# A change to a kernel

A Trainium2 kernel in raw Bass. Each change is traced through the code before it is run; then its result is given, and at the end why.

## The inputs

From the reference program:

~~~python
D_MODEL = 1024
BATCH = 1
SEQ = 256
DEPTH = 2
N_MIXERS = 2
N_A = (DEPTH + 1) // 2
N_B = DEPTH // 2
SSM_EXPAND = 2
D_INNER = SSM_EXPAND * D_MODEL
SSM_HEAD_DIM = 64
SSM_HEADS = D_INNER // SSM_HEAD_DIM
SSM_GROUPS = 8
SSM_HPG = SSM_HEADS // SSM_GROUPS
SSM_STATE = 128
CONV_K = 4
CONV_DIM = D_INNER + 2 * SSM_GROUPS * SSM_STATE
SSM_IN_DIM = D_INNER + CONV_DIM + SSM_HEADS
NORM_GROUP = D_INNER // SSM_GROUPS
CHUNK = 128
DT_MIN = 0.001
DT_MAX = 0.1
MLA_HEADS = 16
Q_LORA = 384
KV_LORA = 256
QK_NOPE = 64
QK_ROPE = 32
V_DIM = 64
QK_DIM = QK_NOPE + QK_ROPE
MLA_IN_DIM = Q_LORA + KV_LORA + QK_ROPE
ROPE_THETA = 10000.0
Q_BLOCK = 128
D_FF = 2816
EPS = 1e-6
DEPTH_2 = 1
CHUNK_2 = 64
MLSTM_HEADS = 4
MLSTM_HD = D_MODEL // MLSTM_HEADS
MLSTM_W = MLSTM_HEADS * MLSTM_HD
DIFF_HEADS = 8
DIFF_HD = D_MODEL // (2 * DIFF_HEADS)
DIFF_W = DIFF_HEADS * 2 * DIFF_HD
RET_HEADS = 4
RET_HD = D_MODEL // RET_HEADS
RET_W = RET_HEADS * RET_HD
N_IN = sum(IN_SIZES)
def setup_inputs(seed=0):
    out = dict(first_inputs(seed))
    for name, value in second_inputs(seed + 1).items():
        if name != "x":
            out[name + "_2"] = value
    return out
def setup_inputs(seed=0):
    import zlib
    import numpy as np
    out = dict(_drawn_inputs(seed))
    spreads = {}
    factors = {'mla_q_a_norm': 6.337,
     'mla_q_norm': 6.525,
     'mla_k_norm': 6.452,
     'diff_lambda_2': 5.429,
     'diff_subln_2': 2.903}
    for name, (base, spread) in spreads.items():
        noise = np.random.default_rng([zlib.crc32(name.encode()), seed]).standard_normal(out[name].shape)
        drawn = base * np.exp(spread * noise) if base else spread * noise
        out[name] = __import__('jax').numpy.asarray(drawn.astype(out[name].dtype))
    for name, factor in factors.items():
        out[name] = (out[name] * factor).astype(out[name].dtype)
    return out
~~~

## The kernel

This version passes the check below. Parts that the changes do not touch are left out, as marked.

~~~python
import math
from contextlib import ExitStack
import numpy as np
import concourse.bass as bass
from concourse import mybir
FP32 = mybir.dt.float32
FP32R = mybir.dt.float32r
I32 = mybir.dt.int32
ALU = mybir.AluOpType
ACT = mybir.ActivationFunctionType
AX = mybir.AxisListType
P = 128
# ... lines 13 to 15 left out
KD = DM // P
# ... lines 17 to 20 left out
SLOTS = 3
BLK = 2048
# ... lines 23 to 44 left out
LINE = 512
# ... lines 46 to 50 left out
def rows_block(w, k0, nk, c0, nc):
    v = w.rearrange("(c p) n -> p c n", p=P)
    a, columns = nk // 2, slice(c0, c0 + nc) if isinstance(c0, int) else bass.ds(c0, nc)
# ... lines 54 to 66 left out
    def link(self, ins):
        self.mark(ins)
        self.wait()
def build(nc, x, positions, norm_w, ffn_w_gate, ffn_w_up, ffn_w_down, ssm_w_in, ssm_conv_w,
# ... lines 71 to 75 left out
    with ctx:
# ... lines 77 to 96 left out
        def down_block(wd, j):
            v = wd.rearrange("(c p) n -> p c n", p=P)
            return Block(BLK, [(lambda t, h=h: t[:, h * DM:(h + 1) * DM].rearrange("p (k n) -> p k n", k=1),
# ... lines 100 to 174 left out
        raw = [sb(f"raw{s}", [P, BLK], align=LINE) for s in range(SLOTS)]
        whi = [sb(f"whi{s}", [P, BLK], FP32R, align=LINE) for s in range(SLOTS)]
        wlo = [sb(f"wlo{s}", [P, BLK], FP32R, align=LINE) for s in range(SLOTS)]
        raw_loaded = [sem(f"raw_loaded{s}") for s in range(SLOTS)]
        hi_done, lo_done, block_used = sem("hi_done"), sem("lo_done"), sem("block_used")
        xs_ = sb("x_sb", [P, NT, DM])
        xn = sb("xn", [P, NT, DM])
        XT = sb("XT", [P, KD, 2, SEQ], FP32R, align=LINE)
        aT = sb("aT", [P, 2, 2 * SEQ], FP32R, align=LINE)
        aTh, aTl = aT[:, 0, :], aT[:, 1, :]
        XTh, XTl = XT[:, :, 0, :], XT[:, :, 1, :]
# ... lines 186 to 190 left out
        cols = [sb(f"cols{i}", [P, P]) for i in range(3)]
# ... lines 192 to 194 left out
        half_hi, half_lo = sem("half_block_hi"), sem("half_block_lo")
# ... lines 196 to 205 left out
        PS = ctx.enter_context(nc.psum_tensor("PS", [P, 8, 512], FP32))
# ... lines 207 to 224 left out
        F_NAMES = "gate_added gate_summed silu_done up_summed a_done ah_done al_done"
        N_NAMES = "sq_done var_done rstd_done half_done spread_done row_done t_done h_done l_done"
        S_NAMES = "scaled_done h_done l_done"
        F, S_N, S_X = sems("ffn", F_NAMES), sems("norm", N_NAMES), sems("scaled", S_NAMES)
# ... lines 229 to 232 left out
        def normed(i, k):
            return S_N["l_done"], KD * i + k + 1
# ... lines 235 to 238 left out
        def load_block(sp, b, n, it=0):
            if n >= SLOTS or not isinstance(it, int):
                sp.wait_ge(lo_done, n + 1 - SLOTS + SLOTS * it)
            for place, src in b.loads:
                sp.dma_start(place(raw[n % SLOTS]), src).then_inc(raw_loaded[n % SLOTS], 16)
        def split_hi(act, n, it=0):
            s, size = n % SLOTS, blocks[n].size
            act.wait_ge(raw_loaded[s], 32 * (n // SLOTS + 1) + 32 * it)
            if n >= SLOTS or not isinstance(it, int):
                act.wait_ge(block_used, n + 1 - SLOTS + SLOTS * it)
            act.activation(whi[s][:, 0:size], raw[s][:, 0:size], ACT.Copy).then_inc(hi_done, 1)
        def split_lo(dve, n, it=0):
            s, size = n % SLOTS, blocks[n].size
            dve.wait_ge(hi_done, n + 1 + SLOTS * it)
            dve.tensor_tensor(wlo[s][:, 0:size], raw[s][:, 0:size], whi[s][:, 0:size].bitcast(FP32),
                              ALU.subtract).then_inc(lo_done, 1)
        def wait_block(pe, n, it=0):
            pe.wait_ge(lo_done, n + 1 + SLOTS * it)
        def wait_high(pe, n, it=0):
            pe.wait_ge(hi_done, n + 1 + SLOTS * it)
# ... lines 259 to 265 left out
        def mul_rows(pe, n, it, k0, nk, width, banks, first, last, Xh=XTh, Xl=XTl, ready=None, part=None):
            s, part = n % SLOTS, part or range(nk)
            wait_high(pe, n, it)
            for k in part:
                if ready is not None:
                    pe.wait_ge(*ready(k0 + k))
                sl = slice(k * width, (k + 1) * width)
                for t in range(NT):
                    ts_ = slice(t * P, (t + 1) * P)
                    by_high(pe, banks[t], Xh[:, k0 + k, ts_], Xl[:, k0 + k, ts_], whi[s][:, sl], first and k == 0)
            wait_block(pe, n, it)
            for k in part:
                sl = slice(k * width, (k + 1) * width)
                for t in range(NT):
                    m = pe.matmul(banks[t], Xh[:, k0 + k, t * P:(t + 1) * P], wlo[s][:, sl], start=False,
# ... lines 281 to 284 left out
        def mul_out_part(pe, n, lefts, t, k, first, last, bank=lambda t, c: psD[:, 2 * t + c, :], halves=(0, 1)):
            s, (lh, ll) = n % SLOTS, lefts[k]
            for c in halves:
                sl = slice(k * DM + c * 512, k * DM + (c + 1) * 512)
                m = mm3(pe, bank(t, c), lh(t), ll(t), whi[s][:, sl], wlo[s][:, sl], first and k == 0, last and k == 1)
            return m
        def mul_out_held(pe, n, lefts, cells, hold):
            s = n % SLOTS
            wait_high(pe, n)
            for part in (cells[0:2], cells[2:4]):
                if part == cells[2:4]:
                    pe.wait_ge(*hold)
                for k in range(2):
                    for t, c in part:
                        sl = slice(k * DM + c * 512, k * DM + (c + 1) * 512)
                        by_high(pe, psD[:, 2 * t + c, :], lefts[k][0](t), lefts[k][1](t), whi[s][:, sl], k == 0)
            wait_block(pe, n)
            for k in range(2):
                for t, c in cells:
                    sl = slice(k * DM + c * 512, k * DM + (c + 1) * 512)
                    m = pe.matmul(psD[:, 2 * t + c, :], lefts[k][0](t), wlo[s][:, sl], start=False, stop=False)
            m.then_inc(block_used, 1)
        def mul_out(pe, n, it, lefts, first, last, bank=lambda t, c: psD[:, 2 * t + c, :], by_half=None,
# ... lines 308 to 320 left out
            for k in range(2):
                for t in range(NT):
                    for c in range(2):
                        sl = slice(k * DM + c * 512, k * DM + (c + 1) * 512)
                        by_high(pe, bank(t, c), lefts[k][0](t), lefts[k][1](t), whi[s][:, sl], first and k == 0)
            wait_block(pe, n, it)
            for k in range(2):
                for t in range(NT):
                    for c in range(2):
                        sl = slice(k * DM + c * 512, k * DM + (c + 1) * 512)
                        m = pe.matmul(bank(t, c), lefts[k][0](t), wlo[s][:, sl], start=False, stop=last and k == 1)
# ... lines 332 to 348 left out
        def mul_features(pe, n, bank, it=0):
            s = n % SLOTS
            wait_high(pe, n, it)
            for c in range(2):
                o = bank[:, c * SEQ:(c + 1) * SEQ]
                for k in range(KD):
                    sl = slice(k * 2 * P + c * P, k * 2 * P + (c + 1) * P)
                    pe.matmul(o, whi[s][:, sl], XTh[:, k, :], start=(k == 0), stop=False)
                    pe.matmul(o, whi[s][:, sl], XTl[:, k, :], start=False, stop=False)
                if c == 0:
                    wait_block(pe, n, it)
                for k in range(KD):
                    m = pe.matmul(o, wlo[s][:, k * 2 * P + c * P:k * 2 * P + (c + 1) * P], XTh[:, k, :], start=False,
                                  stop=(k == KD - 1))
            m.then_inc(block_used, 1)
            return m
        def high_by_both(pe, o, n, c, k):
            sl = slice(k * 2 * P + c * P, k * 2 * P + (c + 1) * P)
            return pe.matmul(o, whi[n % SLOTS][:, sl], XT[:, k, :, :].rearrange("p a n -> p (a n)"),
                             start=(k == 0), stop=False)
        def low_by_high(pe, o, n, c, k):
            sl = slice(k * 2 * P + c * P, k * 2 * P + (c + 1) * P)
            return pe.matmul(o[:, 0:SEQ], wlo[n % SLOTS][:, sl], XTh[:, k, :], start=False, stop=(k == KD - 1))
        def mul_pairs(pe, n, banks, it=0):
            pairs_high(pe, n, banks, it)
            pairs_low(pe, n, banks, it)
        def pairs_high(pe, n, banks, it=0):
            wait_high(pe, n, it)
            for c in range(2):
                for k in range(KD):
                    high_by_both(pe, banks[:, c, :], n, c, k)
        def pairs_low(pe, n, banks, it=0):
            wait_block(pe, n, it)
            for c in range(2):
                for k in range(KD):
                    m = low_by_high(pe, banks[:, c, :], n, c, k)
            m.then_inc(block_used, 1)
        def mul_first_pairs(pe, n, norm, gate, up):
            first, second = range(KD // 2), range(KD // 2, KD)
            wait_high(pe, n)
            for k in first:
                pe.wait_ge(*normed(norm, k))
                for c in range(2):
                    high_by_both(pe, gate[:, c, :], n, c, k)
            turn_x(pe, norm, 1)
            wait_block(pe, n)
            for c in range(2):
                for k in first:
                    low_by_high(pe, gate[:, c, :], n, c, k)
            wait_high(pe, n + 1)
            pe.wait_ge(*added(norm, 3))
            for c in range(2):
                for k in first:
                    high_by_both(pe, up[:, c, :], n + 1, c, k)
            for k in second:
                pe.wait_ge(*normed(norm, k))
                for c in range(2):
                    high_by_both(pe, gate[:, c, :], n, c, k)
            for c in range(2):
                for k in second:
                    m = low_by_high(pe, gate[:, c, :], n, c, k)
            m.then_inc(block_used, 1)
            spread_rstd(pe, norm, PS[:, 0, 0:SEQ])
            for c in range(2):
                for k in second:
                    high_by_both(pe, up[:, c, :], n + 1, c, k)
            wait_block(pe, n + 1)
            for c in range(2):
                for k in range(KD):
                    m = low_by_high(pe, up[:, c, :], n + 1, c, k)
            m.then_inc(block_used, 1)
        def mul_start_pairs(pe, gate, up):
            first, second = range(KD // 2), range(KD // 2, KD)
            for k in first:
                pe.wait_ge(half_hi, k // 2 + 1)
                pe.wait_ge(*normed(0, k))
                for c in range(2):
                    high_by_both(pe, gate[:, c, :], 0, c, k)
            turn_x(pe, 0, 1)
            pe.wait_ge(half_lo, 1)
            for c in range(2):
                for k in first:
                    low_by_high(pe, gate[:, c, :], 0, c, k)
            wait_high(pe, 0)
            for k in second:
# ... lines 434 to 447 stand in the diff
            for i in range(3):
                pe.transpose(ROWS_AT[i], rows[i][0:ROWS_IN[i], :], ident[0:ROWS_IN[i], 0:ROWS_IN[i]]).then_inc(s_rowt, 1)
            wait_block(pe, 1)
            for c in range(2):
                for k in range(KD):
                    m = low_by_high(pe, up[:, c, :], 1, c, k)
            m.then_inc(block_used, 1)
            pe.wait_ge(s_rowc, 4)
        def mul_first_features(pe, n, norm, banks=PS[:, 2:4, :]):
            s = n % SLOTS
            wait_high(pe, n)
            for k in range(KD):
                pe.wait_ge(*scaled(norm, k))
                for c in range(2):
                    sl = slice(k * 2 * P + c * P, k * 2 * P + (c + 1) * P)
                    o = banks[:, c, 0:SEQ]
                    pe.matmul(o, whi[s][:, sl], XTh[:, k, :], start=(k == 0), stop=False)
                    pe.matmul(o, whi[s][:, sl], XTl[:, k, :], start=False, stop=False)
            wait_block(pe, n)
            for c in range(2):
                for k in range(KD):
                    sl = slice(k * 2 * P + c * P, k * 2 * P + (c + 1) * P)
                    m = pe.matmul(banks[:, c, 0:SEQ], wlo[s][:, sl], XTh[:, k, :], start=False, stop=(k == KD - 1))
            m.then_inc(block_used, 1)
        def mul_narrow(pe, n, parts):
            s, size = n % SLOTS, blocks[n].size // KD
            wait_block(pe, n)
            for o, c0, width in parts:
                for k in range(KD):
                    sl = slice(k * size + c0, k * size + c0 + width)
                    pe.matmul(o, whi[s][:, sl], XTh[:, k, :], start=(k == 0), stop=False)
                    pe.matmul(o, whi[s][:, sl], XTl[:, k, :], start=False, stop=False)
                    m = pe.matmul(o, wlo[s][:, sl], XTh[:, k, :], start=False, stop=(k == KD - 1))
            m.then_inc(block_used, 1)
        FEATURE_BANK = (2, 1, 0, 3)
        def features(i):
            if i == 0:
                return PS[:, 2:4, 0:SEQ]
            return psD[:, FEATURE_BANK[i % 4], :].rearrange("p (c n) -> p c n", c=2)
        def halves(a):
            return [(lambda t, k=k: a[0][:, k * SEQ + t * P:k * SEQ + (t + 1) * P],
                     lambda t, k=k: a[1][:, k * SEQ + t * P:k * SEQ + (t + 1) * P]) for k in range(2)]
        A_T = (aTh, aTl)
        A_LAST = (last_hi[:, :], last_lo[:, :])
        def flat(a):
            return a[:, :, :].rearrange("p c n -> p (c n)")
        ROWS_AT = [PS[:, 7, i * P:i * P + ROWS_IN[i]] for i in range(3)]
        GATE, UP = PS[:, 6:8, :], PS[:, 4:6, :]
        UP0 = PS[:, 2:4, :]
        def ffn_pe(pe, i, norm, after):
            n0, f0 = N[f"ffn{i}"], NFF * i
            if norm:
                mul_first_pairs(pe, n0, norm, UP, UP0)
            else:
                mul_start_pairs(pe, UP, UP0)
            pairs_high(pe, n0 + 2, GATE)
            pe.wait_ge(F["gate_added"], f0 + 1)
            pairs_high(pe, n0 + 3, UP)
            pairs_low(pe, n0 + 2, GATE)
            pairs_low(pe, n0 + 3, UP)
            pe.wait_ge(F["al_done"], f0 + 1)
            mul_out(pe, n0 + 4, 0, halves(A_T), True, False)
            with pe.Fori(1, NFF - 1) as j:
                pe.wait_ge(F["gate_added"], f0 + j + 1)
                pairs_high(pe, n0 + 2, GATE, j)
                pe.wait_ge(F["up_summed"], f0 + j + 1)
                pairs_high(pe, n0 + 3, UP, j)
                pairs_low(pe, n0 + 2, GATE, j)
                pairs_low(pe, n0 + 3, UP, j)
                pe.wait_ge(F["al_done"], f0 + j + 1)
                mul_out(pe, n0 + 4, j, halves(A_T), False, False)
            pe.wait_ge(F["al_done"], f0 + NFF)
            last_product(pe, n0 + 3 * NFF - 1, halves(A_LAST), BY_TILE if after is None else BY_HALF, after)
        def ffn_act(act, i, at, norm):
            n0, f0 = N[f"ffn{i}"], NFF * i
            def silu(j):
                act.wait_ge(F["gate_summed"], f0 + j + 1)
                act.activation(flat(ff_s), flat(ff_s), ACT.Silu).then_inc(F["silu_done"], 1)
            def left_hi(j, a, free=None):
                if free is not None:
                    act.wait_ge(block_used, free)
                act.wait_ge(F["a_done"], f0 + j + 1)
                act.activation(a, flat(ff_a), ACT.Copy).then_inc(F["ah_done"], 1)
            hi_upto(act, at, n0 + 2)
            row_act(act, norm, PS[:, 0, 0:SEQ])
            if norm == 0:
                act.wait_ge(s_rowt, 4)
                for r in range(3):
                    act.activation(cols[r][:, COLS_AT[r]:ROWS_IN[r]], ROWS_AT[r][:, COLS_AT[r]:], ACT.Copy)\
# ... lines 537 to 552 left out
        def ffn_dve(dve, i, at, norm):
# ... lines 554 to 572 left out
            def left_lo(j, hi, lo):
                dve.wait_ge(F["ah_done"], f0 + j + 1)
                dve.tensor_tensor(lo, flat(ff_a), hi.bitcast(FP32), ALU.subtract).then_inc(F["al_done"], 1)
            lo_upto(dve, at, n0 + 1)
            dve.wait_ge(S_N["row_done"], ROWS_OF_RSTD[norm])
            gate_sum(0, UP, n0 + 1)
            lo_upto(dve, at, n0 + 2)
            gated(0, n0 + 2, up=UP0)
            split_lo(dve, n0 + 3)
            left_lo(0, aTh[:, :], aTl[:, :])
            split_lo(dve, n0 + 4)
            gate_sum(1, GATE, n0 + 3)
            gated(1, n0 + 4, f0 + 1)
            split_lo(dve, n0 + 5)
            with dve.Fori(1, NFF - 1) as j:
                split_lo(dve, n0 + 3, j)
                left_lo(j, aTh[:, :], aTl[:, :])
                split_lo(dve, n0 + 4, j)
                gate_sum(j + 1, GATE, n0 + 3 + 3 * j)
                gated(j + 1, n0 + 4 + 3 * j, f0 + j + 1)
                split_lo(dve, n0 + 5, j)
            at.n = n0 + 3 * NFF
            left_lo(NFF - 1, *A_LAST)
            lo_upto(dve, at, at.n)
        def hi_upto(act, at, n):
            while at.n <= min(n, NB - 1):
                split_hi(act, at.n)
                at.n += 1
        def lo_upto(dve, at, n):
            while at.n <= min(n, NB - 1):
                split_lo(dve, at.n)
                at.n += 1
        XT_BANK = [6, 7, 0, 1]
        def x_turned(c):
            return PS[:, XT_BANK[c // 2], (c % 2) * SEQ:(c % 2 + 1) * SEQ]
        def turn_x(pe, i, c):
            if i:
                pe.wait_ge(*added(i, 1 if c == 0 else 3))
            else:
                pe.wait_ge(x_in[c], 16 * NT)
            for k in range(c * KD // 2, (c + 1) * KD // 2):
                for t in range(NT):
                    m = pe.transpose(x_turned(k)[:, t * P:(t + 1) * P], xs_[:, t, k * P:(k + 1) * P], ident[:, :])
                if k % 2:
                    m.then_inc(S_N["t_done"], 1)
        def keep_busy(pe, times, bank):
            for _ in range(times):
                pe.matmul(PS[:, bank, 0:SEQ], ones[:, 0:P], ones[:, :], start=True, stop=True)
        def spread_rstd(pe, i, o):
            pe.wait_ge(S_N["rstd_done"], i + 1)
            for t in range(NT):
                m = pe.transpose(o[:, t * P:(t + 1) * P], rstd[:, t:t + 1].to_broadcast([P, P]), ident[:, :])
            m.then_inc(S_N["spread_done"], 1)
        def row_act(act, i, o):
            act.wait_ge(S_N["spread_done"], ROWS_OF_RSTD[i])
            act.activation(rstd_row, o, ACT.Copy).then_inc(S_N["row_done"], 1)
        def adds(dve, i, order, used, scale):
            def add(q):
                t, c = order[q]
                dve.wait_ge(*((quarter_done, 3 * (i - 1) + q + 1) if q < 3 else (block_used, used)))
                dve.scalar_tensor_tensor(out=xs_[:, t, c * 512:(c + 1) * 512], in0=psD[:, 2 * t + c, :], scalar=scale(t),
                                         in1=xs_[:, t, c * 512:(c + 1) * 512], op0=ALU.mult, op1=ALU.add)\
                   .then_inc(x_added, 1)
            return add
        def add_ffn(dve, i, ffn):
            dve.wait_ge(S_N["half_done"], i)
            return adds(dve, i, BY_HALF, N[f"ffn{ffn}"] + 3 * NFF, lambda t: rstd_half[:, t:t + 1])
        def norm_act(act, i, col, Xh=XTh):
            S = S_N
            def high(c):
                for k in range(c * KD // 2, (c + 1) * KD // 2):
                    act.wait_ge(S["t_done"], 4 * i + k // 2 + 1)
                    act.activation(Xh[:, k, :], x_turned(k), ACT.Copy, scale=cols[0][:, col + k:col + k + 1])\
                       .then_inc(S["h_done"], 1)
            high(0)
            for t in range(NT):
                act.wait_ge(*added(i, 2 + t))
                act.activation(xn[:, t, :], xs_[:, t, :], ACT.Square, accum_out=stat[:, t:t + 1]).then_inc(S["sq_done"], 1)
            high(1)
        def start_act(act, at):
            S, half = S_N, BLK // 2
# ... lines 654 to 660 stand in the diff
                act.activation(whi[0][:, sl], raw[0][:, sl], ACT.Copy).then_inc(half_hi, 1)
            quarter(0)
            high(2)
            high(3)
# ... lines 665 to 674 stand in the diff
                act.activation(xn[:, t, :], xs_[:, t, :], ACT.Square, accum_out=stat[:, t:t + 1]).then_inc(S["sq_done"], 1)
        def start_dve(dve, at, own):
            half = BLK // 2
            def low(k):
                dve.scalar_tensor_tensor(out=XTl[:, k, :], in0=x_turned(k), scalar=cols[0][:, k:k + 1],
                                         in1=XTh[:, k, :].bitcast(FP32), op0=ALU.mult, op1=ALU.subtract)\
                   .then_inc(S_N["l_done"], 1)
            dve.wait_ge(S_N["t_done"], 1)
            for k in range(2):
                own.link(dve.tensor_scalar(XTh[:, k, :], x_turned(k), cols[0][:, k:k + 1], None, ALU.mult))
                low(k)
            dve.wait_ge(S_N["h_done"], 2)
            for k in range(2, 4):
                low(k)
# ... lines 689 to 698 stand in the diff
            rstd_tables(dve, 0)
        def variance(dve, i):
            dve.wait_ge(S_N["sq_done"], NT * (i + 1))
            dve.tensor_scalar(var[:, :], stat[:, :], 1.0 / DM, EPS, ALU.mult, ALU.add).then_inc(S_N["var_done"], 1)
        def rstd_tables(dve, i):
            dve.wait_ge(S_N["rstd_done"], i + 1)
            dve.tensor_scalar(rstd_half[:, :], rstd[:, :], 0.5, None, ALU.mult).then_inc(S_N["half_done"], 1)
        def x_low(dve, i, col, c, Xh=XTh, Xl=XTl):
            for k in range(c * KD // 2, (c + 1) * KD // 2):
                dve.wait_ge(S_N["h_done"], KD * i + 2 * (k // 2) + 2)
                dve.scalar_tensor_tensor(out=Xl[:, k, :], in0=x_turned(k), scalar=cols[0][:, col + k:col + k + 1],
                                         in1=Xh[:, k, :].bitcast(FP32), op0=ALU.mult, op1=ALU.subtract)\
                   .then_inc(S_N["l_done"], 1)
        def norm_dve(dve, i, col, add, at=None, upto=None, Xh=XTh, Xl=XTl):
            for q in range(3):
                add(q)
            x_low(dve, i, col, 0, Xh, Xl)
            add(3)
            if upto is not None:
                lo_upto(dve, at, upto)
            variance(dve, i)
            if upto is not None:
                rstd_tables(dve, i)
            x_low(dve, i, col, 1, Xh, Xl)
            if upto is None:
                rstd_tables(dve, i)
        def scaled_x(i, k):
            return zs[:, k // 4, (4 + k % 4) * SEQ:(5 + k % 4) * SEQ] if i == 1 else GT[:, k // 4, k % 4 * SEQ:(k % 4 + 1) * SEQ]
        def scaled_dve(dve, i, col):
            s0 = KD if i == 6 else 0
            dve.wait_ge(S_N["row_done"], ROWS_OF_RSTD[i])
            for c in range(2):
                ks = range(c * KD // 2, (c + 1) * KD // 2)
                for k in ks:
                    dve.scalar_tensor_tensor(out=scaled_x(i, k), in0=x_turned(k),
                                             scalar=cols[0][:, col + k:col + k + 1], in1=rstd_row, op0=ALU.mult, op1=ALU.mult)\
                       .then_inc(S_X["scaled_done"], 1)
                for k in ks:
                    dve.wait_ge(S_X["h_done"], s0 + k + 1)
                    dve.tensor_tensor(XTl[:, k, :], scaled_x(i, k), XTh[:, k, :].bitcast(FP32), ALU.subtract)\
                       .then_inc(S_X["l_done"], 1)
        def scaled_act(act, i):
            s0 = KD if i == 6 else 0
            for k in range(KD):
                act.wait_ge(S_X["scaled_done"], s0 + k + 1)
                act.activation(XTh[:, k, :], scaled_x(i, k), ACT.Copy).then_inc(S_X["h_done"], 1)
        def norm_pool(pool, i):
            pool.wait_ge(S_N["var_done"], i + 1)
            pool.tensor_tensor(rstd[:, :], var[:, :], neghalf[:, 0:NT], ALU.pow).then_inc(S_N["rstd_done"], 1)
        def left_pe(pe, S, src, ready, blocks_of=range(4)):
            for b in blocks_of:
                pe.wait_ge(*ready(b))
                for c in range(2):
                    for t in range(NT):
                        k = 2 * b + c
                        m = pe.transpose(flatG[:, (2 * k + t) * P:(2 * k + t + 1) * P], src[:, t, k * P:(k + 1) * P],
                                         ident[:, :])
                m.then_inc(S["lt"], 1)
        def left_act(act, S, Xh, base=0, blocks_of=range(4)):
            for b in blocks_of:
                act.wait_ge(S["lt"], base + b + 1)
                act.activation(Xh[:, 2 * b:2 * b + 2, :], PS[:, 4 + b, :].rearrange("p (k n) -> p k n", k=2), ACT.Copy)\
                   .then_inc(S["lh"], 1)
        def left_dve(dve, S, Xh, Xl, base=0, blocks_of=range(4)):
            for b in blocks_of:
                dve.wait_ge(S["lh"], base + b + 1)
                dve.tensor_tensor(Xl[:, 2 * b:2 * b + 2, :], PS[:, 4 + b, :].rearrange("p (k n) -> p k n", k=2),
                                  Xh[:, 2 * b:2 * b + 2, :].bitcast(FP32), ALU.subtract).then_inc(S["ll"], 1)
        def project_pe(pe, S, n, Xh, Xl, base, cells, hold, turn_rest=None, by_tile=None, by_half=None,
                       turn_within=None):
            for b in range(4):
                pe.wait_ge(S["ll"], base + b + 1)
                left = [(lambda t, k=k: Xh[:, k, t * P:(t + 1) * P], lambda t, k=k: Xl[:, k, t * P:(t + 1) * P])
                        for k in (2 * b, 2 * b + 1)]
                if b == 0:
                    mul_out_held(pe, n, left, cells, hold)
                    if turn_rest is not None:
                        turn_rest()
                elif by_tile and b == 3:
                    last_product(pe, n + b, left, by_tile)
# ... lines 779 to 851 left out
        def ssm_pe(pe):
# ... lines 853 to 865 left out
            pe.wait_ge(S_N["row_done"], ROWS_OF_RSTD[1])
# ... lines 867 to 895 left out
            def scores(g):
# ... lines 897 to 904 left out
                for t in range(NT):
                    if g == 0:
                        pe.wait_ge(A["nat"], 7 + t)
                    rows_of = slice(t * 2 * SSM_HEADS, (t + 1) * 2 * SSM_HEADS)
# ... lines 909 to 917 left out
            def outputs(g):
# ... lines 919 to 924 left out
                for t in range(NT):
                    for r in range(SSM_R):
                        hc = slice((g * SSM_R + r) * SSM_P, (g * SSM_R + r + 1) * SSM_P)
# ... lines 928 to 961 left out
        def conv_act(act, S, i, n, tiles, taps, bias, prev):
            if n is not None:
                act.wait_ge(block_used, n + 1)
                if i >= 2:
                    act.wait_ge(S["silu"], i - 1)
# ... lines 967 to 969 left out
                m.then_inc(S["acc"], 1)
            if prev is not None:
                act.wait_ge(S["tap"], i)
                act.activation(prev, conv_acc[:, (i - 1) % 2, :, :], ACT.Silu).then_inc(S["silu"], 1)
        def conv_dve(dve, own, S, i, tiles, taps):
            dve.wait_ge(S["acc"], i + 1)
            for j in range(CONV_K - 2, -1, -1):
# ... lines 977 to 983 left out
                else:
                    m.then_inc(S["tap"], 1)
        def ssm_taps(ct, j):
            return cols[1][:, j * (XBC // P) + ct:j * (XBC // P) + ct + 1]
        def ssm_act(act, at):
# ... lines 989 to 1000 left out
            for i in range(NXB + 1):
# ... lines 1002 to 1019 left out
                conv_act(act, A, i, (nx + i if i else N["bc0"]) if i < NXB else None, xbc_tiles(i) if i < NXB else None, ssm_taps,
                         lambda ct: cols[0][:, 80 + ct:81 + ct], prev)
# ... lines 1022 to 1026 left out
            def high(g):
                act.wait_ge(A["gt"], g + 1)
                for c in range(2):
                    k = 2 * g + c
                    act.activation(gTh[:, k, :], psG[:, g % 2, c * SEQ:(c + 1) * SEQ], ACT.Copy,
                                   scale=cols[0][:, 112 + k:113 + k]).then_inc(A["gh"], 1)
# ... lines 1033 to 1042 left out
            for g in range(-1, SSM_G):
                if g + 1 < SSM_G:
# ... lines 1045 to 1047 left out
                    act.activation(cross[:, (g + 1) % 2, :], psT[:, P:SEQ], ACT.Copy)
# ... lines 1049 to 1070 left out
        def ssm_nat(act, b):
            act.wait_ge(A["turned"], b + 1)
            act.activation(xs_nat[:, :, b * 256:(b + 1) * 256],
                           psG[:, b % 2, :].rearrange("p (t n) -> p t n", t=NT), ACT.Copy).then_inc(A["nat"], 1)
        def ssm_dve(dve, at, own):
# ... lines 1076 to 1088 left out
            def decay_sums():
# ... lines 1090 to 1094 left out
                dve.tensor_scalar(hrow[:, H_DA, :], hrow[:, H_ACS, :], hrow[:, H_ACS, P - 1:P], None, ALU.subtract)\
# ... lines 1096 to 1101 left out
            def sums_lo():
                dve.wait_ge(A["dta"], 3)
                for r in range(SSM_R):
                    m = dve.scalar_tensor_tensor(out=by_rank[H:2 * H, r, :], in0=hrow[:, H_ACS, :],
                                                 scalar=of_rank[:, r:r + 1], in1=by_rank[0:H, r, :].bitcast(FP32),
                                                 op0=ALU.mult, op1=ALU.subtract)
# ... lines 1108 to 1131 left out
            def low(g):
                dve.wait_ge(A["gh"], 2 * g + 2)
                for c in range(2):
                    k = 2 * g + c
                    m = dve.scalar_tensor_tensor(out=gTl[:, k, :], in0=psG[:, g % 2, c * SEQ:(c + 1) * SEQ],
                                                 scalar=cols[0][:, 112 + k:113 + k], in1=gTh[:, k, :].bitcast(FP32),
                                                 op0=ALU.mult, op1=ALU.subtract)
                m.then_inc(A["gl"], 1)
# ... lines 1140 to 1148 left out
            for g in range(-1, SSM_G):
                gs = slice(g * 256, (g + 1) * 256)
                if g + 1 < SSM_G:
# ... lines 1152 to 1154 left out
                    for t, k in enumerate((slice(0, P), slice(SEQ, TRI))):
# ... lines 1156 to 1173 left out
                if g >= 6:
                    low(g - 6)
# ... lines 1176 to 1180 left out
            for g in range(1, SSM_G):
# ... lines 1182 to 1186 left out
                if g > 1:
                    low(g)
# ... lines 1189 to 1297 left out
        def fill_count(kind, g, half):
            return [f[:3] for f in FILL_ORDER].index((kind, g, half)) + 1
# ... lines 1300 to 1307 left out
        def mla_pe(pe):
            nq, nk = N["cq"], N["kvr"]
            G = [psG[:, t, 0:QL] for t in range(NT)]
            mul_first_rows(pe, nq, 4, G, QL, XTh, XTl, None)
# ... lines 1312 to 1324 left out
            def turn_heads(kind, g, half, bank):
                i = fill_count(kind, g, half)
# ... lines 1327 to 1334 left out
                for h in range(2):
                    for t in range(NT):
                        m = pe.transpose(PS[0:DQ, bank, h * SEQ + t * P:h * SEQ + (t + 1) * P],
                                         src[:, t, 2 * half + h, :], ident[:, :])
# ... lines 1339 to 1384 left out
            def left_of(b):
                return [(lambda t, k=k: XTh[:, k, t * P:(t + 1) * P], lambda t, k=k: XTl[:, k, t * P:(t + 1) * P])
# ... lines 1387 to 1433 left out
        def mla_act(act, at):
# ... lines 1435 to 1437 left out
            act.wait_ge(S_N["rstd_done"], 5)
# ... lines 1439 to 1442 left out
            def c_hi(c):
                act.wait_ge(M["ct"], min(2 * (c // 2) + 2, 3) if c < 3 else 5)
                o = C_AT[c] * SEQ
                act.activation(cTh[:, c, :], flatD[:, o:o + SEQ], ACT.Copy, scale=cols[2][:, 64 + c:65 + c])\
                   .then_inc(M["ch"], 1)
            def q_copy(g):
# ... lines 1449 to 1451 left out
                act.activation(q_of(g), Q_BANKS[g][:, :, 0:4 * DQ].rearrange("p t (h d) -> p t h d", d=DQ), ACT.Copy)\
# ... lines 1453 to 1459 left out
            def kv_copy(g):
# ... lines 1461 to 1464 left out
                act.activation(v_nat[:, :, 4 * g:4 * g + 4, :], kv_out(g)[:, :, :, DN:DN + DV], ACT.Copy)\
                   .then_inc(M["vcopied"], 1)
            def turned(kind, g, half, bank):
                i = fill_count(kind, g, half)
                act.wait_ge(M["turned"], i)
                dst, h = (qT if kind == "q" else kT), 4 * g + 2 * half
                act.activation(dst[:, h:h + 2, :], PS[0:DQ, bank, :].rearrange("p (h n) -> p h n", h=2), ACT.Copy,
# ... lines 1472 to 1492 left out
            for t in range(NT):
                act.activation(k_nat[:, :, t, :, DN:DQ], krot[:, t, :].unsqueeze(1).unsqueeze(1).to_broadcast([P, 2, 4, DR]),
                               ACT.Copy).then_inc(M["kb"], 1)
# ... lines 1496 to 1498 left out
            def left_hi(b):
                act.wait_ge(M["o"], 2 * b + 2)
                act.activation(XTh[:, 2 * b:2 * b + 2, :], outputs_of(b), ACT.Copy).then_inc(M["lh"], 1)
            for h in range(MH + 3):
                if h in FILLS:
                    turned(*FILLS[h])
                if h < MH:
# ... lines 1506 to 1508 left out
                    for t, sl in enumerate((slice(0, P), slice(P, TRI))):
                        act.activation(prob[:, h % 2, sl], sS[:, h % 2, sl], ACT.Exp, scale=DQ ** -0.5,
                                       bias=nmx[:, h % 2, t:t + 1], accum_out=psum_[:, t, h:h + 1]).then_inc(M["e"], 1)
                if 2 <= h < MH + 2:
# ... lines 1513 to 1516 left out
                    act.activation(probT[:, g % 2, :], psT[:, 0:TRI], ACT.Copy).then_inc(M["ptc"], 1)
# ... lines 1518 to 1544 left out
        def mla_dve(dve, at, own):
# ... lines 1546 to 1560 left out
            def c_lo(c):
                dve.wait_ge(M["ch"], min(2 * (c // 2) + 2, 3) if c < 3 else 5)
                o = C_AT[c] * SEQ
                dve.scalar_tensor_tensor(out=cTl[:, c, :], in0=flatD[:, o:o + SEQ], scalar=cols[2][:, 64 + c:65 + c],
                                         in1=cTh[:, c, :].bitcast(FP32), op0=ALU.mult, op1=ALU.subtract)\
# ... lines 1566 to 1583 left out
            def k_rope():
# ... lines 1585 to 1590 left out
                dve.tensor_tensor(k1, ktmp[:, 0, :, 0:HR], ktmp[:, 1, :, HR:DR], ALU.subtract)
# ... lines 1592 to 1626 left out
            def left_lo(b):
                dve.wait_ge(M["lh"], b + 1)
                dve.tensor_tensor(XTl[:, 2 * b:2 * b + 2, :], outputs_of(b),
                                  XTh[:, 2 * b:2 * b + 2, :].bitcast(FP32), ALU.subtract).then_inc(M["ll"], 1)
            def divide(h):
                dve.wait_ge(M["e"], 2 * h + 2)
                own.link(dve.reciprocal(rsum[:, :, h], psum_[:, :, h]))
                for t, sl in enumerate((slice(0, P), slice(P, TRI))):
                    m = dve.tensor_scalar(prob[:, h % 2, sl], prob[:, h % 2, sl], rsum[:, t, h:h + 1], None, ALU.mult)
                m.then_inc(M["pn"], 1)
            for h in range(MH + 1):
                if h < MH:
# ... lines 1639 to 1641 left out
                    for t, sl in enumerate((slice(0, P), slice(P, TRI))):
# ... lines 1643 to 1681 left out
        def mla_pool(pool, own):
            half = neghalf[:, 0:1]
# ... lines 1684 to 1686 left out
            pool.tensor_tensor(mrs[:, 1:3, :], mvar[:, 1:3, :], half.unsqueeze(2).to_broadcast([P, 2, NT]), ALU.pow)\
# ... lines 1688 to 1690 left out
            def rope(g):
# ... lines 1692 to 1699 left out
                pool.tensor_tensor(q[:, :, :, DN:DN + HR], rtmp[:, 0, :, :, 0:HR], rtmp[:, 1, :, :, HR:DR], ALU.subtract)
# ... lines 1701 to 1773 left out
        B = sems("b2", "in x0 e gq gr gcolt gcol acc tap silu cp gev vone hs yv fcp s seg w W o sq var r h "
                       "lt lh ll dm nm de aw at atc ssq lam dtab rtab zsq zvar zr half y1")
# ... lines 1776 to 1819 left out
        def b2_pe(pe):
            pe_n = N["if"]
            mul_first_rows(pe, N["mv"], 6, [psG[:, t, :] for t in range(NT)], 512, HTh, HTl, PS[:, 2, 0:SEQ])
            pe.wait_ge(S_N["row_done"], ROWS_OF_RSTD[6])
# ... lines 1824 to 1866 left out
            def diff_scores(h):
                if h:
                    pe.wait_ge(B["dm"], h)
                for c in range(2):
                    ps = slice(c * DHD, (c + 1) * DHD)
# ... lines 1872 to 1926 left out
            project_pe(pe, B, N["ret_out"], HTh, HTl, 8, BY_TILE, (B["gev"], 10), by_half=B["half"],
# ... lines 1928 to 1933 left out
        def b2_taps(ct, j):
            return cols[2][:, j * 2 * KD + ct:j * 2 * KD + ct + 1]
        def values_act(act, at, n, dst):
            for c in range(2):
                hi_upto(act, at, n + 2 * c + 3)
                act.wait_ge(block_used, n + 2 * c + 2)
                act.activation(dst(c), PS[:, 2 * c:2 * c + 2, :] if dst(c).shape[-1] == 512 else
                               PS[:, 2 * c:2 * c + 2, :].rearrange("p t (h n) -> p t h n", h=2), ACT.Copy)\
# ... lines 1942 to 1969 left out
        def retention_values(act, c):
            act.wait_ge(block_used, N["rv"] + 4 * c + 2)
            act.activation(RV[:, :, c * 512:(c + 1) * 512], PS[:, 2:4, :], ACT.Copy).then_inc(B["cp"], 1)
        def b2_act(act, at):
# ... lines 1974 to 1979 left out
            for t in range(NT):
                m = act.activation(Vh[:, t, 0:2, 0:LD], psG[:, t, :].rearrange("p (h n) -> p h n", h=2), ACT.Copy,
# ... lines 1982 to 2002 left out
            act.activation(Vh[:, :, 2:4, 0:LD], PS[:, 1:3, :].rearrange("p t (h n) -> p t h n", h=2), ACT.Copy)\
# ... lines 2004 to 2018 left out
            for h in range(DH + 1):
                hi_upto(act, at, filled(h))
                if h < DH:
                    act.wait_ge(B["nm"], h + 1)
                    for t, sl in enumerate((slice(0, P), slice(P, TRI))):
# ... lines 2024 to 2034 left out
                if h >= 1:
# ... lines 2036 to 2039 left out
                    act.activation(AWT[:, :], psT[:, 0:TRI], ACT.Copy).then_inc(B["atc"], 1)
# ... lines 2041 to 2075 left out
        def post_dve(dve, own, i, gain_ready, order, scale=None):
# ... lines 2077 to 2091 left out
            def add(n):
# ... lines 2093 to 2101 left out
                sl = slice(c * 512, (c + 1) * 512)
# ... lines 2103 to 2112 left out
        def head_norm_dve(dve, own, i, width, eps_scale=None):
# ... lines 2114 to 2126 left out
        def b2_dve(dve, at, own):
# ... lines 2128 to 2151 left out
            def gate_sums():
# ... lines 2153 to 2155 left out
                own.link(dve.tensor_tensor(grow[:, G_D, :], grow[:, G_I, :], grow[:, G_B, :], ALU.subtract))
# ... lines 2157 to 2174 left out
            for h in range(LH + 1):
                if h < LH:
# ... lines 2177 to 2180 left out
                    for t, (sl, c0) in enumerate(((slice(0, SEQ), 0), (slice(SEQ, TRI), P))):
                        m = dve.scalar_tensor_tensor(out=gate_w[:, sl], in0=psG[:, 1, c0:SEQ],
                                                     scalar=lcol[:, 0, t, h:h + 1], in1=later[:, sl],
                                                     op0=ALU.subtract, op1=ALU.max)
# ... lines 2185 to 2221 left out
            own.link(dve.tensor_tensor(neglam[:, :], lsum[:, 1:2], lsum[:, 0:1], ALU.subtract))
# ... lines 2223 to 2225 left out
            for h in range(DH + 3):
# ... lines 2227 to 2243 left out
                if 1 <= h <= DH:
# ... lines 2245 to 2252 left out
                    for t, sl in enumerate((slice(0, P), slice(P, TRI))):
# ... lines 2254 to 2300 left out
            def gated(c, lo, hi):
                sl = slice(c * 512 + lo, c * 512 + hi)
# ... lines 2303 to 2305 left out
            def y_sum(b):
                sl = slice(b * 256, (b + 1) * 256)
                dve.tensor_tensor(Y[:, :, sl], Y[:, :, sl], GT[:, :, sl], ALU.add).then_inc(B["yv"], 1)
            dve.wait_ge(B["half"], 1)
# ... lines 2310 to 2328 left out
        def b2_pool(pool, own):
# ... lines 2330 to 2340 left out
            pool.tensor_tensor(grow[:, G_F, :], grow[:, G_F, :], grow[:, G_Q, :], ALU.subtract).then_inc(B["gq"], 1)
# ... lines 2342 to 2366 left out
        def _(sp):
# ... lines 2368 to 2382 left out
            def first_block(k, nk, done):
                v = ffn_w_gate[0, 0].rearrange("(c p) n -> p c n", p=P)
                sp.dma_start(raw[0][:, k * FCH:(k + nk) * FCH].rearrange("p (k n) -> p k n", n=FCH),
                             v[:, k:k + nk, 0:FCH]).then_inc(done, 16)
# ... lines 2387 to 2391 left out
            first_block(4, 2, raw_loaded[0])
            first_block(6, 2, raw_loaded[0])
# ... lines 2394 to 2427 left out
            for q, (t, c) in enumerate(BY_TILE):
                sl = slice(c * 512, (c + 1) * 512)
# ... lines 2430 to 2459 left out
        def _(act):
# ... lines 2461 to 2463 left out
            act.activation(cols[0][:, 0:48], PS[:, 2, 0:48], ACT.Copy).then_inc(s_rowc, 1)
# ... lines 2465 to 2554 left out
~~~

## The check

Each version is built for the chip and then run in the instruction-level simulator with its race detector on. The run must end, and the outputs must be finite and agree with the reference within bounds. A version can fail by a data race, a semaphore race, a deadlock, NaN or inf, wrong values, a read of memory that it has not written, or a refusal by the build. The simulator fills memory that was never written with NaN and refuses most reads of bytes that still belong to an earlier tile.

## Change 1, to the kernel above

~~~diff
--- before.py
+++ after.py
@@ -434,14 +434,20 @@
                 pe.wait_ge(*normed(0, k))
                 for c in range(2):
                     high_by_both(pe, gate[:, c, :], 0, c, k)
-            wait_block(pe, 0)
-            for c in range(2):
-                for k in second:
+            for k in second:
+                if k == KD // 2:
+                    pe.wait_ge(half_lo, 2)
+                elif k == 3 * KD // 4:
+                    wait_block(pe, 0)
+                for c in range(2):
                     m = low_by_high(pe, gate[:, c, :], 0, c, k)
             m.then_inc(block_used, 1)
-            wait_high(pe, 1)
-            for c in range(2):
-                for k in range(KD):
+            for k in range(KD):
+                if k == 0:
+                    pe.wait_ge(half_hi, 3)
+                elif k == KD // 2:
+                    wait_high(pe, 1)
+                for c in range(2):
                     high_by_both(pe, up[:, c, :], 1, c, k)
             spread_rstd(pe, 0, PS[:, 0, 0:SEQ])
             pe.wait_ge(s_rows, 16 * (len(NROW) - 1))
@@ -654,7 +660,7 @@
             def high(k):
                 act.wait_ge(S["t_done"], k // 2 + 1)
                 act.activation(XTh[:, k, :], x_turned(k), ACT.Copy, scale=cols[0][:, k:k + 1])\
-                   .then_inc(S["h_done"], 3 if k == KD // 2 else 1)
+                   .then_inc(S["h_done"], 1 if k < KD // 2 else 3)
             def quarter(q):
                 act.wait_ge(quarter_in[q], 16)
                 sl = slice(q * half // 2, (q + 1) * half // 2)
@@ -665,10 +671,12 @@
             quarter(1)
             act.wait_ge(raw_loaded[0], 32)
             act.activation(whi[0][:, half:BLK], raw[0][:, half:BLK], ACT.Copy).then_inc(hi_done, 1)
-            for k in range(KD // 2, KD):
+            for k in range(3 * KD // 4, KD):
                 high(k)
-            at.n = 1
-            hi_upto(act, at, 1)
+            act.wait_ge(raw_loaded[1], 32)
+            act.activation(whi[1][:, 0:half], raw[1][:, 0:half], ACT.Copy).then_inc(half_hi, 1)
+            act.activation(whi[1][:, half:BLK], raw[1][:, half:BLK], ACT.Copy).then_inc(hi_done, 1)
+            at.n = 2
             act.wait_ge(x_in[0], 16 * NT)
             act.wait_ge(x_in[1], 16 * NT)
             for t in range(NT):
@@ -689,10 +697,16 @@
             dve.wait_ge(half_hi, 2)
             dve.tensor_tensor(wlo[0][:, 0:half], raw[0][:, 0:half], whi[0][:, 0:half].bitcast(FP32),
                               ALU.subtract).then_inc(half_lo, 1)
+            dve.wait_ge(S_N["t_done"], 3)
+            for k in range(4, 6):
+                own.link(dve.tensor_scalar(XTh[:, k, :], x_turned(k), cols[0][:, k:k + 1], None, ALU.mult))
+                low(k)
+            for k in range(6, 8):
+                dve.wait_ge(S_N["h_done"], 5 + 3 * (k - 6))
+                low(k)
             dve.wait_ge(hi_done, 1)
-            dve.tensor_tensor(wlo[0][:, half:BLK], raw[0][:, half:BLK], whi[0][:, half:BLK].bitcast(FP32),
-                              ALU.subtract).then_inc(lo_done, 1)
-            x_low(dve, 0, 0, 1)
+            for sl, done in ((slice(half, half + half // 2), half_lo), (slice(half + half // 2, BLK), lo_done)):
+                dve.tensor_tensor(wlo[0][:, sl], raw[0][:, sl], whi[0][:, sl].bitcast(FP32), ALU.subtract).then_inc(done, 1)
             at.n = 1
             lo_upto(dve, at, 1)
             variance(dve, 0)
~~~

### Trace

1. Hunks in order.
- Hunk 1 (`mul_start_pairs`): the low pass over `wlo[0]` for k=4..7 goes k-outer and waits `half_lo` 2, then `wait_block(pe, 0)`. The high pass over `whi[1]` goes k-outer and waits `half_hi` 3, then `wait_high(pe, 1)`. Banks: gate 4,5 and up 2,3.
- Hunk 2 (`high`): increments of `h_done` become 1 for k<4 and 3 otherwise.
- Hunk 3 (`start_act`): `high(4)` and `high(5)` go. Block 1 is copied in two halves with `half_hi` and `hi_done`, and `at.n = 2`.
- Hunk 4 (`start_dve`): VectorE makes `XTh` and `XTl` for k=4,5 and waits `h_done` 5 and 8 for k=6,7. The second half of `wlo[0]` goes in two pieces, signalling `half_lo`, then `lo_done`.

2. Low pass. With KD=8 and BLK=2048 a k takes 256 columns, so half=1024. k=4,5 read `wlo[0]` columns 1024..1535. VectorE's first piece is `slice(half, half + half // 2)` = 1024..1535 and raises `half_lo` from 1 to 2. k=6,7 read 1536..2047, the piece behind `lo_done` 1. Waits and bytes match. `stop` still falls at k=7 for each c, and c=0 and c=1 have separate banks (`UP = PS[:, 4:6, :]`), so the interleave clears no other group's bits.

3. High pass over block 1. `half_hi` gets 1 from `quarter(0)`, 2 from `quarter(1)` and 3 from the copy `whi[1][:, 0:half]`. k=0..3 read columns 0..1023, exactly that copy. k=4..7 follow `wait_high(pe, 1)`, meaning `hi_done` 2: the `whi[0]` half gives 1 and `whi[1][:, half:BLK]` gives 2. Each up bank starts once, at k=0. The later `wait_block(pe, 1)` still guards `wlo[1]`.

4. Does `split_lo(1)` read an unordered first half of `whi[1]`? VectorE waits `hi_done` 2, raised by ScalarE's second copy. The first copy is just before it on ScalarE, whose queue is strict FIFO, and that same shape, one increment for a run of writes, stands in `m.then_inc(A["gl"], 1)`. That precedent alone closes nothing for ScalarE; the FIFO and streaming one element per cycle make the second copy's end later than the first's. No fault is shown. The load is covered by `act.wait_ge(raw_loaded[1], 32)`, the value `split_hi` computes for n=1.

5. `h_done` totals. Before: high(2), high(3) give 2, high(4) adds 3 to 5, then 6, 7, 8. After: 2 from k=2,3, then high(6) gives 5 and high(7) gives 8. The total stays KD, so later norms with base `KD * i` stay right. `dve.wait_ge(S_N["h_done"], 2)` still means both k=2,3.

6. k=4,5 on VectorE. `turn_x(pe, 0, 1)` raises `t_done` to 3 after k=5 and 4 after k=7. VectorE waits 3, writes `XTh[:, k, :]` from `x_turned(k)`, and `own.link` waits for that write before `low(k)` reads it. `x_turned(4)` and `x_turned(5)` lie in `XT_BANK[2]` = bank 0. ScalarE no longer reads bank 0 here, and TensorE meanwhile writes k=6,7 to bank 1. `cols[0]` columns 4,5 come from the same copy as columns 0,1. TensorE reads the result after `normed(0, 4)`, `l_done` 5; the lows are issued in order 0..7, so counts fit. No fault there.

7. k=6,7. `x_turned(6)` is `PS[:, 1, 0:256]` and `x_turned(7)` is `PS[:, 1, 256:512]`: `XT_BANK[3]` = 1 for both, on all partitions. ScalarE runs high(6), high(7) back to back; each reads bank 1. The VectorE wait for k=6 is 5+3*0 = 5, reached when high(6) ends. `low(6)` then has `in0=x_turned(6)`, a VectorE read of bank 1. Is anything holding it until high(7) is done? The only wait before it is 5; the wait for 8 stands after `low(6)`, before `low(7)`. ScalarE has no wait on `l_done` before high(7), only `t_done` 4, already met. So `low(6)` and high(7) are unordered on bank 1.

8. Does a read beside a read count, since the columns are disjoint? The Trainium skill's PSUM page says two engines among TensorE, ScalarE and VectorE on one bank and quadrant at once raise `PSUM_COLLISION`, reads against reads and disjoint columns included. The earlier code obeyed it: `x_low` waits `2 * (k // 2) + 2`, thus 8 for both k=6 and k=7, the whole bank pair. The removed `x_low(dve, 0, 0, 1)` carried that wait. The new 5 gives it up.

9. Does timing hide it? VectorE may come to the wait early, as before it stand only small ops on bank 0; ScalarE has two block copies ahead of high(6). VectorE then wakes at 5 just as high(7) runs. If VectorE is late, the overlap vanishes in time but the order is still absent.

10. Remaining places. `spread_rstd` writes bank 0 after TensorE has waited `l_done` 8, which follows VectorE's last read of bank 0. No cycle: ScalarE raises `hi_done` 1 before high(6), so VectorE waiting `h_done` 5 and then `hi_done` 1 is served; TensorE issued `turn_x(pe, 0, 1)` before its wait for `half_lo`. `raw[0]` is reloaded after `lo_done` 1, now raised by the last piece, behind the third quarter on VectorE's FIFO. `at.n` is 2 on ScalarE, matching two blocks done.

11. Weighing. Counts, columns and cycles close. The one open place is `low(6)` against high(7) on bank 1, unordered on every schedule and likely to overlap in time. The forecast is a PSUM bank conflict reported as a data race; the doubt is whether the detector counts a pair of reads.

Verdict before the run: it fails with a data race (chance of passing: 27 in 100).

### Result

The version failed with a data race.

~~~text
PsumBankConflict: PSUM bank conflict (core 0): DVE READ(PS) and the earlier Activation READ(PS) both use PSUM bank 1, partitions 0-31, and nothing orders them: the earlier instruction is Activation instruction #9 and engine DVE is only synchronized with Activation instructions through #8.
Prior Instruction I-1117 : ACT Activation out=[dt.float32r@XT_set+3584:[[4096, 128], [1, 256]]] in=[dt.float32@PS_set+768:[[4096, 128], [1, 256]], 0, dt.float32@cols0_set+7:[[128, 128], [1, 1]], 0] func=ActivationFunctionType.Copy  update:S[norm_h_done]+=3
Current Instruction I-2773 : DVE TensorScalarPtr wait:S[norm_h_done]>=5 out=[dt.float32r@XT_set+3328:[[4096, 128], [1, 256]]] in=[dt.float32@PS_set+512:[[4096, 128], [1, 256]], dt.float32@cols0_set+6:[[128, 128], [1, 1]], dt.float32@XT_set+3072:[[4096, 128], [1, 256]]] op0=AluOpType.mult reverse0=False op1=AluOpType.subtract reverse1=False apply_transpose=False is_tensor_scalar_addr=False is_scalar_tensor_tensor=True is_tensor_tensor_scan=False negate_second_output=False  update:S[norm_l_done]++1
~~~

## Trying a fix

Step 7 found it: I-2773 is `low(6)`, waiting `norm_h_done` 5, and I-1117 is `high(7)`, Activation #9, both reading bank 1; VectorE is ordered only through #8, `high(6)`. The repair must wait for 8, `KD`, before the first VectorE read of bank 1.

~~~diff
--- before.py
+++ after.py
@@ -703,5 +703,5 @@
                 low(k)
             for k in range(6, 8):
-                dve.wait_ge(S_N["h_done"], 5 + 3 * (k - 6))
+                dve.wait_ge(S_N["h_done"], KD)
                 low(k)
             dve.wait_ge(hi_done, 1)
~~~

`h_done` reaches 8 only when `high(7)` ends, so both low passes over bank 1 follow ScalarE's last read there. ScalarE needs `t_done` 4 and loads for that, nothing VectorE still owes, so no cycle arises. Totals stay `KD`. The remaining doubt is a second fault behind the first, in the split of block 1 or in left-out lines; the printed counts, columns and banks close. Chance of passing: 88 in 100.

The patched version passed the check.

The patched version passed: with the count `KD` both low passes over bank 1 follow `high(7)`, and nothing else in the run is refused; it was not run on a chip. The patch cures the fault. It gives up only the overlap of `low(6)` with `high(7)`, which the bank forbids; the rest of the change stays. No other printed place needs the same mending: k=2,3 already wait for 2.

## Why change 1 failed

The rule is on the Trainium skill's PSUM page: no two of TensorE, ScalarE and VectorE may use one bank and quadrant at once, reads against reads included. In the passing kernel, `x_low` waited `KD * i + 2 * (k // 2) + 2`, which is 8 for both k. A chip would be harmed whenever the reads overlap: that page measured `PSUM_COLLISION` and wrong data for a ScalarE read beside a VectorE read.

The trace in hindsight. The forecast before the first run was right. Step 7 decided it, with the wait of 5 for k=6. The result settles the doubt in step 11: a pair of reads counts for the detector.

Step 9 is false in "only small ops on bank 0": the subtract into `wlo[0][:, 0:half]`, 1024 columns, also stands before that wait. It follows `dve.wait_ge(half_hi, 2)`, so `quarter(1)` is already done when VectorE reaches the wait for 5, and of the "two block copies" only the `hi_done` one can still lie ahead of `high(6)`.

Step 4 set its analogy aside and closed on ScalarE's FIFO and a streaming estimate; the patched version keeps that code and passes.

To carry over. When a wait that covered a pair of tiles is split into one count per tile, check whether both tiles share a PSUM bank and quadrant; if another engine may still be reading or writing the second tile, something must order that access and the first tile's reader, even for reads of disjoint columns; here the reader's wait takes the count for the pair.
